# Pacing of the decode-sample value steps against the prompt attention stages in the shared interleaving schedule

A Trainium2 kernel in raw Bass, reviewed for correctness before it was run.

## The reference

~~~python
import math
import jax
import jax.numpy as jnp
from jax import lax
import numpy as np
D_MODEL = 1024
BATCH = 1
SEQ = 512
DEPTH = 1
DEC_BATCH = 8
DEC_SEQ = 1
PAST_LEN = 4096
PAGE_SIZE = 128
MIX_WIDTH = D_MODEL
ATTN_WIDTH = MIX_WIDTH // 2
CONV_CH = MIX_WIDTH - ATTN_WIDTH
DIFF_HEADS = 4
V_DIM = ATTN_WIDTH // DIFF_HEADS
QK_DIM = V_DIM // 2
QK_COLS = DIFF_HEADS * 2 * QK_DIM
IN_COLS = 2 * QK_COLS + ATTN_WIDTH + 2 * CONV_CH
CONV_K = 31
ROPE_THETA = 10000.0
Q_BLOCK = 128
N_EXPERTS = 32
TOP_K = 4
D_FF = D_MODEL
SWIGLU_LIMIT = 7.0
SWIGLU_ALPHA = 1.702
EPS = 1e-6
NEG = -1e30
kernel_name = "hymba_conformer_diffattn_moe_step"
def _rmsnorm(x, w):
    xf = x.astype(jnp.float32)
    y = xf * lax.rsqrt(jnp.mean(xf * xf, axis=-1, keepdims=True) + EPS)
    return (y * w.astype(jnp.float32)).astype(x.dtype)
def _layernorm(x, g, b):
    xf = x.astype(jnp.float32)
    mu = jnp.mean(xf, axis=-1, keepdims=True)
    xc = xf - mu
    y = xc * lax.rsqrt(jnp.mean(xc * xc, axis=-1, keepdims=True) + EPS)
    return (y * g.astype(jnp.float32) + b.astype(jnp.float32)).astype(x.dtype)
def _rope(x, pos):
    half = QK_DIM // 2
    inv = jnp.power(ROPE_THETA, -jnp.arange(half, dtype=jnp.float32) / half)
    ang = pos[:, None] * inv[None, :]
    cos = jnp.cos(ang)[None, :, None, None, :]
    sin = jnp.sin(ang)[None, :, None, None, :]
    xf = x.astype(jnp.float32)
    x1, x2 = xf[..., :half], xf[..., half:]
    return jnp.concatenate([x1 * cos - x2 * sin, x2 * cos + x1 * sin], axis=-1).astype(x.dtype)
def _project(x, pos, norm1_w, w_in, q_norm_w, k_norm_w):
    B, S, _ = x.shape
    h = _rmsnorm(x, norm1_w)
    p = h @ w_in
    q = p[..., :QK_COLS].reshape(B, S, DIFF_HEADS, 2, QK_DIM)
    k = p[..., QK_COLS:2 * QK_COLS].reshape(B, S, DIFF_HEADS, 2, QK_DIM)
    v = p[..., 2 * QK_COLS:2 * QK_COLS + ATTN_WIDTH].reshape(B, S, DIFF_HEADS, V_DIM)
    ua = p[..., IN_COLS - 2 * CONV_CH:IN_COLS - CONV_CH]
    ub = p[..., IN_COLS - CONV_CH:]
    u = ua * jax.nn.sigmoid(ub)
    q = _rope(_rmsnorm(q, q_norm_w), pos)
    k = _rope(_rmsnorm(k, k_norm_w), pos)
    return q, k, v, u
def _lambda(lq1, lk1, lq2, lk2, lam_init):
    f = jnp.float32
    return (jnp.exp(jnp.sum(lq1.astype(f) * lk1.astype(f)))
            - jnp.exp(jnp.sum(lq2.astype(f) * lk2.astype(f))) + lam_init)
def _scores(q, k):
    s = jnp.einsum('bqhcd,bkhcd->bhcqk', q, k, preferred_element_type=jnp.float32)
    return s * (QK_DIM ** -0.5)
def _diff_weights(s, lam):
    p = jax.nn.softmax(s, axis=-1)
    return p[:, :, 0] - lam * p[:, :, 1]
def _diff_attn_prompt(q, k, v, lam):
    B, S = q.shape[0], q.shape[1]
    nb = S // Q_BLOCK
    qb = jnp.moveaxis(q.reshape(B, nb, Q_BLOCK, DIFF_HEADS, 2, QK_DIM), 1, 0)
    vf = v.astype(jnp.float32)
    kpos = jnp.arange(S)
    def block(args):
        qblk, i = args
        qpos = i * Q_BLOCK + jnp.arange(Q_BLOCK)
        s = jnp.where(kpos[None, :] <= qpos[:, None], _scores(qblk, k), NEG)
        a = _diff_weights(s, lam)
        return jnp.einsum('bhqk,bkhd->bqhd', a, vf)
    o = lax.map(block, (qb, jnp.arange(nb)))
    return jnp.moveaxis(o, 0, 1).reshape(B, S, DIFF_HEADS, V_DIM)
def _diff_attn_sample(q, k_new, v_new, k_past, v_past, lam):
    sq = q.shape[1]
    n_past = k_past.shape[1]
    causal = jnp.arange(sq)[None, :] <= jnp.arange(sq)[:, None]
    s = jnp.concatenate([_scores(q, k_past), jnp.where(causal, _scores(q, k_new), NEG)], axis=-1)
    a = _diff_weights(s, lam)
    o_past = jnp.einsum('bhqk,bkhd->bqhd', a[..., :n_past], v_past.astype(jnp.float32))
    o_new = jnp.einsum('bhqk,bkhd->bqhd', a[..., n_past:], v_new.astype(jnp.float32))
    return o_past + o_new
def _diff_head_out(o, subln_w, lam_init, dtype):
    B, S = o.shape[0], o.shape[1]
    o = _rmsnorm(o, subln_w) * (1.0 - lam_init)
    return o.reshape(B, S, ATTN_WIDTH).astype(dtype)
def _conv_mixer(u_ext, conv_w, conv_b, ln_g, ln_b):
    y = lax.conv_general_dilated(u_ext, conv_w[:, None, :].astype(u_ext.dtype),
                                 window_strides=(1,), padding='VALID',
                                 dimension_numbers=('NWC', 'WIO', 'NWC'),
                                 feature_group_count=CONV_CH)
    y = y + conv_b.astype(y.dtype)
    return jax.nn.silu(_layernorm(y, ln_g, ln_b))
def _moe(h, router_w, router_b, w_gate_up, b_gate_up, w_down, b_down):
    T, D = h.shape
    logits = (h @ router_w).astype(jnp.float32) + router_b.astype(jnp.float32)
    top_vals, top_idx = lax.top_k(logits, TOP_K)
    gates = jax.nn.softmax(top_vals, axis=-1)
    n_assign = T * TOP_K
    blk = max(8, min(256, n_assign // N_EXPERTS))
    n_blocks = -(-n_assign // blk) + N_EXPERTS
    flat_e = top_idx.reshape(-1).astype(jnp.int32)
    order = jnp.argsort(flat_e)
    sorted_e = flat_e[order]
    tok = (order // TOP_K).astype(jnp.int32)
    counts = jnp.bincount(flat_e, length=N_EXPERTS).astype(jnp.int32)
    padded = (counts + blk - 1) // blk * blk
    pad_end = jnp.cumsum(padded)
    pad_start = pad_end - padded
    start = jnp.cumsum(counts) - counts
    dest = pad_start[sorted_e] + jnp.arange(n_assign, dtype=jnp.int32) - start[sorted_e]
    row_tok = jnp.zeros((n_blocks * blk,), jnp.int32).at[dest].set(tok)
    xs = h[row_tok].reshape(n_blocks, blk, D)
    blk_e = jnp.minimum(jnp.searchsorted(pad_end, jnp.arange(n_blocks, dtype=jnp.int32) * blk,
                                         side='right'), N_EXPERTS - 1)
    def expert_block(args):
        xb, e = args
        gu = xb @ w_gate_up[e] + b_gate_up[e]
        g = jnp.minimum(gu[:, :D_FF], SWIGLU_LIMIT)
        u = jnp.clip(gu[:, D_FF:], -SWIGLU_LIMIT, SWIGLU_LIMIT)
        act = (u + 1) * g * jax.nn.sigmoid(SWIGLU_ALPHA * g)
        return act @ w_down[e] + b_down[e]
    ys = lax.map(expert_block, (xs, blk_e)).reshape(n_blocks * blk, D)
    contrib = ys[dest].astype(jnp.float32) * gates.reshape(-1)[order][:, None]
    return jax.ops.segment_sum(contrib, tok, num_segments=T).astype(h.dtype)
def _layer_tail(x, attn, conv, w_out, norm2_w, router_w, router_b, w_gate_up, b_gate_up, w_down, b_down):
    B, S, D = x.shape
    x = x + jnp.concatenate([attn, conv], axis=-1) @ w_out
    h = _rmsnorm(x, norm2_w).reshape(B * S, D)
    return x + _moe(h, router_w, router_b, w_gate_up, b_gate_up, w_down, b_down).reshape(B, S, D)
def setup_inputs(seed: int = 0) -> dict:
    key = jax.random.key(seed)
    it = iter(list(jax.random.split(key, 32)))
    f32 = jnp.float32
    def nrm(shape, scale):
        return scale * jax.random.normal(next(it), shape, f32)
    n_pages = PAST_LEN // PAGE_SIZE
    n_used = DEC_BATCH * n_pages
    n_phys = n_used + max(1, n_used // 4)
    x_prompt = nrm((BATCH, SEQ, D_MODEL), 1.0)
    x_sample = nrm((DEC_BATCH, DEC_SEQ, D_MODEL), 1.0)
    cache_k = nrm((DEPTH, n_phys, PAGE_SIZE, DIFF_HEADS, 2, QK_DIM), 1.0)
    cache_v = nrm((DEPTH, n_phys, PAGE_SIZE, DIFF_HEADS, V_DIM), 1.0)
    state_conv = nrm((DEPTH, DEC_BATCH, CONV_K - 1, CONV_CH), 0.5)
    page_table = jax.random.permutation(next(it), n_phys)[:n_used].reshape(DEC_BATCH, n_pages).astype(jnp.int32)
    return {
        "x_prompt": x_prompt,
        "x_sample": x_sample,
        "cache_k": cache_k,
        "cache_v": cache_v,
        "state_conv": state_conv,
        "page_table": page_table,
        "norm1_w": 1.0 + nrm((DEPTH, D_MODEL), 0.02),
        "w_in": nrm((DEPTH, D_MODEL, IN_COLS), D_MODEL ** -0.5),
        "q_norm_w": 1.0 + nrm((DEPTH, QK_DIM), 0.02),
        "k_norm_w": 1.0 + nrm((DEPTH, QK_DIM), 0.02),
        "lambda_q1": nrm((DEPTH, QK_DIM), 0.1),
        "lambda_k1": nrm((DEPTH, QK_DIM), 0.1),
        "lambda_q2": nrm((DEPTH, QK_DIM), 0.1),
        "lambda_k2": nrm((DEPTH, QK_DIM), 0.1),
        "subln_w": 1.0 + nrm((DEPTH, V_DIM), 0.02),
        "conv_w": nrm((DEPTH, CONV_K, CONV_CH), CONV_K ** -0.5),
        "conv_b": nrm((DEPTH, CONV_CH), 0.01),
        "conv_ln_g": 1.0 + nrm((DEPTH, CONV_CH), 0.02),
        "conv_ln_b": nrm((DEPTH, CONV_CH), 0.01),
        "w_out": nrm((DEPTH, MIX_WIDTH, D_MODEL), MIX_WIDTH ** -0.5),
        "norm2_w": 1.0 + nrm((DEPTH, D_MODEL), 0.02),
        "router_w": nrm((DEPTH, D_MODEL, N_EXPERTS), D_MODEL ** -0.5),
        "router_b": nrm((DEPTH, N_EXPERTS), 0.01),
        "w_gate_up": nrm((DEPTH, N_EXPERTS, D_MODEL, 2 * D_FF), D_MODEL ** -0.5),
        "b_gate_up": nrm((DEPTH, N_EXPERTS, 2 * D_FF), 0.01),
        "w_down": nrm((DEPTH, N_EXPERTS, D_FF, D_MODEL), D_FF ** -0.5),
        "b_down": nrm((DEPTH, N_EXPERTS, D_MODEL), 0.01),
    }
def reference(x_prompt, x_sample, cache_k, cache_v, state_conv, page_table, norm1_w, w_in,
              q_norm_w, k_norm_w, lambda_q1, lambda_k1, lambda_q2, lambda_k2, subln_w,
              conv_w, conv_b, conv_ln_g, conv_ln_b, w_out, norm2_w, router_w, router_b,
              w_gate_up, b_gate_up, w_down, b_down):
    bs, ss = x_sample.shape[0], x_sample.shape[1]
    n_past = page_table.shape[1] * cache_k.shape[2]
    pos_p = jnp.arange(x_prompt.shape[1], dtype=jnp.float32)
    pos_s = n_past + jnp.arange(ss, dtype=jnp.float32)
    xp, xs = x_prompt, x_sample
    kp_l, vp_l, cp_l, ks_l, vs_l, cs_l = [], [], [], [], [], []
    for l in range(DEPTH):
        lam_init = 0.8 - 0.6 * math.exp(-0.3 * l)
        lam = _lambda(lambda_q1[l], lambda_k1[l], lambda_q2[l], lambda_k2[l], lam_init)
        tail = (w_out[l], norm2_w[l], router_w[l], router_b[l], w_gate_up[l], b_gate_up[l], w_down[l], b_down[l])
        conv_p = (conv_w[l], conv_b[l], conv_ln_g[l], conv_ln_b[l])
        q, k, v, u = _project(xp, pos_p, norm1_w[l], w_in[l], q_norm_w[l], k_norm_w[l])
        attn = _diff_head_out(_diff_attn_prompt(q, k, v, lam), subln_w[l], lam_init, xp.dtype)
        u_ext = jnp.pad(u, ((0, 0), (CONV_K - 1, 0), (0, 0)))
        conv = _conv_mixer(u_ext, *conv_p)
        xp = _layer_tail(xp, attn, conv, *tail)
        kp_l.append(k)
        vp_l.append(v)
        cp_l.append(u_ext[:, -(CONV_K - 1):])
        q, k, v, u = _project(xs, pos_s, norm1_w[l], w_in[l], q_norm_w[l], k_norm_w[l])
        k_past = cache_k[l][page_table].reshape(bs, n_past, DIFF_HEADS, 2, QK_DIM)
        v_past = cache_v[l][page_table].reshape(bs, n_past, DIFF_HEADS, V_DIM)
        attn = _diff_head_out(_diff_attn_sample(q, k, v, k_past, v_past, lam), subln_w[l], lam_init, xs.dtype)
        u_ext = jnp.concatenate([state_conv[l].astype(u.dtype), u], axis=1)
        conv = _conv_mixer(u_ext, *conv_p)
        xs = _layer_tail(xs, attn, conv, *tail)
        ks_l.append(k)
        vs_l.append(v)
        cs_l.append(u_ext[:, -(CONV_K - 1):])
    new_k_prompt = jnp.stack(kp_l)
    new_v_prompt = jnp.stack(vp_l)
    new_conv_prompt = jnp.stack(cp_l)
    new_k_sample = jnp.stack(ks_l)
    new_v_sample = jnp.stack(vs_l)
    new_conv_sample = jnp.stack(cs_l)
    return (xp, xs, new_k_prompt, new_v_prompt, new_conv_prompt, new_k_sample, new_v_sample, new_conv_sample)
_drawn_inputs = setup_inputs
def setup_inputs(seed=0):
    import zlib
    import numpy as np
    out = dict(_drawn_inputs(seed))
    spreads = {}
    factors = {'b_gate_up': 8.0, 'b_down': 8.0}
    for name, (base, spread) in spreads.items():
        noise = np.random.default_rng([zlib.crc32(name.encode()), seed]).standard_normal(out[name].shape)
        drawn = base * np.exp(spread * noise) if base else spread * noise
        out[name] = jnp.asarray(drawn.astype(out[name].dtype))
    for name, factor in factors.items():
        out[name] = (out[name] * factor).astype(out[name].dtype)
    return out
~~~

## The kernel before

This version passed the check below.

Parts that the change does not touch are left out, as marked.

~~~python
import math
import numpy as np
import concourse.bass as bass
from concourse import mybir
from contextlib import ExitStack
P = 128
D = 1024
KT = D // P
SEQ, NB = 512, 8
TOK = SEQ + NB
TILES = SEQ // P
H, C, QD, VD = 4, 2, 64, 128
HC = H * C
AW = H * VD
CH = 512
CT = CH // P
TAPS = 31
PAGES, PAGE = 32, 128
GP = 2
NG = PAGES // GP
RING = 4
VRING = 8
V_FEW = 32
LEAD = 4
IN_COLS = 2560
E, TOPK, F = 32, 4, 1024
PAIRS = TOK * TOPK
CAP = P
OVF = PAIRS // CAP
BLOCKS = E + OVF
TCOLS = BLOCKS + 2
UNUSED = 1 << 20
FIRST_KEY = float(1 << 16)
LIMIT, ALPHA = 7.0, 1.702
EPS = 1e-6
NEG = -1e30
SM_SCALE = QD ** -0.5
LAM_INIT = 0.8 - 0.6 * math.exp(0.0)
class Chain:
    def __init__(self, eng, sem, base=0):
        self.eng, self.sem, self.base, self.n = eng, sem, base, 0
    def link(self, ins):
        self.n += 1
        ins.then_inc(self.sem, 1)
        self.eng.wait_ge(self.sem, self.base + self.n)
def hybrid_step(nc, x_prompt, x_sample, cache_k, cache_v, state_conv, page_table, norm1_w, w_in,
                q_norm_w, k_norm_w, lambda_q1, lambda_k1, lambda_q2, lambda_k2, subln_w, conv_w,
                conv_b, conv_ln_g, conv_ln_b, w_out, norm2_w, router_w, router_b, w_gate_up,
                b_gate_up, w_down, b_down, rope_table,
                y_prompt, y_sample, new_k_p, new_v_p, new_conv_p, new_k_s, new_v_s, new_conv_s,
                h2_rows, x2_rows, y_rows, q_rows, s_new_rows, slot_table):
    fp32, bf16, i32, u32 = mybir.dt.float32, mybir.dt.bfloat16, mybir.dt.int32, mybir.dt.uint32
    ACT = mybir.ActivationFunctionType
    ALU = mybir.AluOpType
    X = mybir.AxisListType.X
    ctx = ExitStack()
    with ctx:
        def sb(name, shape, dt=fp32):
            return ctx.enter_context(nc.sbuf_tensor(name, shape, dt))
        def sem(name):
            return ctx.enter_context(nc.semaphore(name))
        SLOT = 4096
        wts = sb("wts", [P, 6 * SLOT])
        w_in_sb = wts[:, 0:5 * SLOT].rearrange("p (c k n) -> p c k n", c=5, k=KT)
        w_out_sb = wts[:, SLOT:3 * SLOT].rearrange("p (k n) -> p k n", k=KT)
        k_ring = wts[:, 5 * SLOT:6 * SLOT].rearrange("p (s g n) -> p s g n", s=RING, g=GP)
        v_ring = sb("v_ring", [P, RING, GP, AW])
        x_in = sb("x_in", [P, D])
        h_tok = sb("h_tok", [P, D])
        h_T = sb("h_T", [P, KT, P])
        qk = sb("qk", [P, 2 * AW])
        rot = sb("rot", [P, 2 * AW])
        exps = [qk[:, 0:SEQ], qk[:, SEQ:2 * SEQ]]
        a_tok = rot[:, 0:SEQ]
        a_T = rot[:, SEQ:2 * SEQ]
        o_tok = h_tok[:, 0:SEQ]
        v_tok = sb("v_tok", [P, TILES, AW])
        u_tok = sb("u_tok", [P, CH])
        q_T = sb("q_T", [P, H, SEQ])
        k_T = sb("k_T", [P, H, SEQ])
        u_T = sb("u_T", [P, CT, TAPS - 1 + SEQ])
        mix = sb("mix", [P, 2 * H * TOK])
        mix_T = mix[:, :].rearrange("p (k n) -> p k n", k=2 * H)
        h_T2 = mix[:, 0:D].rearrange("p (k n) -> p k n", k=KT)
        sext = mix[:, H * TOK:H * TOK + CT * NB * TAPS].rearrange("p (c b j) -> p c b j", c=CT, b=NB)
        norm_b = sb("norm_b", [P, D])
        norm1_T = sb("norm1_T", [P, KT])
        q_b = sb("q_b", [P, 2, AW])
        v_new = sb("v_new", [1, AW])
        s_new = sb("s_new", [1, NB * HC])
        sc = sb("sc", [P, LEAD, PAGES + 1, HC])
        ex = sb("ex", [P, PAGES + 1, HC])
        e_pad = sb("e_pad", [P, H, 32])
        rope = sb("rope", [P, TILES + 1, 2, 32])
        wqk = sb("wqk", [P, 2, QD])
        cw = sb("cw", [P, 2, 2 * QD])
        w_T = sb("w_T", [P, CT, TAPS + 1])
        zs = sb("zs", [P, CT, NB])
        conv_w_in = k_T[0:TAPS, 0, :]
        lam4 = k_T[:, 1, 0:4 * QD].rearrange("p (i n) -> p i n", i=4)
        vecs = k_T[0:16, 2, 0:P]
        state_in = q_T[0:120, 0:2, :]
        vec_T = sb("vec_T", [P, 16])
        neg_gb = sb("neg_gb", [P, 2 * CT])
        sub_w = sb("sub_w", [P, 1])
        ident = sb("ident", [P, P])
        ones = sb("ones", [P, P])
        upper = rope[:, :, :, :].rearrange("p t a n -> p (t a n)")[:, 0:P]
        cmask = sb("cmask", [P, 2, P], bf16)
        cmap = sb("cmap", [P, C, H])
        pad1 = sb("pad1", [P, 1])
        nlam = sb("nlam", [P, 1])
        eps_c = sb("eps_c", [P, 1])
        stl, stn, stp, stq, str_ = [sb(n, [P, w]) for n, w in (
            ("stl", 8), ("stn", 4), ("stp", 48), ("stq", 32), ("str_", 16))]
        ef = rope[0:1, :, :, :].rearrange("p t a n -> p (t a n)")[:, P + 128:P + 128 + TCOLS]
        ot_sq, sto = [rope[:, :, :, :].rearrange("p t a n -> p (t a n)")[:, c:c + w] for c, w in ((P, H * NB), (P + 32, 64))]
        snw = sb("snw", [P, HC])
        pmax = sb("pmax", [P, HC])
        mx = sb("mx", [HC, 1])
        dg = sb("dg", [HC, HC])
        rl = sb("rl", [P, 1])
        coef = sb("coef", [P, H])
        ot = sb("ot", [P, H * NB])
        mask32 = ot
        us = sb("us", [P, AW])
        v_samp = us[0:NB, :]
        iota_o = sb("iota_o", [P, TCOLS - E])
        pages_sb = sb("pages_sb", [1, NB * PAGES], i32)
        route = q_T[:, 2:4, :].rearrange("p a n -> p (a n)")
        onehot = route[:, 0:640].rearrange("p (t k e) -> p t k e", t=TILES + 1, k=TOPK)
        chosen = route[:, 640:800].rearrange("p (t e) -> p t e", e=E)
        gtmp = route[:, 800:928].rearrange("p (k e) -> p k e", e=E)
        r_w = k_T[:, 0, 0:KT * E].rearrange("p (k e) -> p k e", e=E)
        g_T = k_T[0:E, 0, 256:384]
        gsum = k_T[:, 0, 480:480 + E]
        cnt = k_T[:, 0, 384:480].rearrange("p (a e) -> p a e", e=E)
        r_b = sb("r_b", [P, E])
        iota_e = rope[:, :, :, :].rearrange("p t a n -> p (t a n)")[:, P + 96:P + 96 + E]
        w_T_flat = w_T[:, :, :].rearrange("p c j -> p (c j)")
        logit = w_T_flat[:, 0:E]
        top8 = w_T_flat[:, E:E + 8]
        idx8 = w_T_flat[:, E + 8:E + 16].bitcast(u32)
        idxf = w_T_flat[:, E + 16:E + 24]
        gates, rankk = [w_T_flat[:, c:c + (TILES + 1) * TOPK].rearrange("p (t k) -> p t k", k=TOPK)
                        for c in (E + 24, E + 44)]
        PS = [ctx.enter_context(nc.psum_tensor(f"bank{i}", [P, 512], fp32)) for i in range(8)]
        A, T, U, O, M, S7 = PS[0:2], PS[2:4], PS[4], PS[5], PS[6], PS[7]
        bd = q_T[0:E, 0:2, :].rearrange("p a n -> p (a n)")
        g_act, u_act, s_act, act_tok = [[q_T[:, n, :], half_row] for n, half_row in enumerate(
            (qk[:, 0:512], qk[:, 512:1024], rot[:, 0:512], rot[:, 512:1024]))]
        act_T = [k_T[:, n, :].rearrange("p (k n) -> p k n", n=P) for n in range(2)]
        y_sb = k_T[:, 2:4, :].rearrange("p a n -> p (a n)")
        xg = h_tok
        xg_by_k = h_tok[:, :].rearrange("t (p k) -> t k p", k=KT)
        hg_T = h_T
        b_split = u_T[:, :, :].rearrange("p a n -> p (a n)")[:, 0:F].bitcast(bf16)
        sel = v_tok[:, 0, 0:P // 2].bitcast(bf16)
        pick3 = v_tok[:, 0, 64:64 + E // 2].bitcast(bf16)
        slots = v_tok[:, 1, 0:TCOLS].bitcast(i32)
        slot_tok = v_tok[:, 1, 64:64 + TCOLS].bitcast(i32)
        g_idx = v_tok[:, 1, 128:129].bitcast(i32)
        y_idx = v_tok[:, 1, 129:130].bitcast(i32)
        e_tab = v_tok[0:1, 1, 192:192 + TCOLS].bitcast(i32)
        n_ovf = v_tok[0:1, 1, 250:251].bitcast(i32)
        n_tok = v_tok[0:1, 1, 256:256 + TCOLS].bitcast(i32)
        at_rank = v_tok[:, 3, :].rearrange("p (k r) -> p k r", k=TOPK)
        id_of = v_tok[:, 2, 64:64 + TOPK * E].rearrange("p (k e) -> p k e", k=TOPK)
        pair_no = v_tok[:, 2, 192:192 + (TILES + 1) * TOPK].rearrange("p (t k) -> p t k", k=TOPK)
        iota_r = v_tok[:, 2, 256:256 + CAP]
        slot_sum = v_tok[:, 2, 384:384 + E]
        slot_free = v_tok[:, 2, 416:416 + E]
        late_rank = [x_in[:, :].rearrange("p (a r) -> p a r", r=CAP),
                     q_b[:, :, :].rearrange("p a n -> p (a n)").rearrange("p (a r) -> p a r", r=CAP), at_rank]
        late_id = norm_b[:, 0:(TILES + 1) * TOPK * (TCOLS - E)].rearrange("p (a c) -> p a c", c=TCOLS - E)
        late_sum = norm_b[:, 512:512 + TCOLS - E]
        late_free = norm_b[:, 544:544 + TCOLS - E]
        ad = norm_b[:, 600:680].rearrange("p (a n) -> p a n", a=4)
        chosen_sum = v_tok[:, 2, 448:448 + E]
        big = y_sb[:, 0:(TILES + 1) * TOPK * E].rearrange("p (t e) -> p t e", e=E)
        v_flat = v_ring[:, :, :, :].rearrange("p r g n -> p (r g n)")
        b_stage = wts[0:96, 4 * SLOT:4 * SLOT + 2 * F]
        row_key, key, ahead, place = [v_tok[0:E, 1, c:c + E] for c in (320, 352, 384, 416)]
        col_key, col_e, col_n, key_e, rank_e, odd_place, place_e = [v_tok[0:E, 1, 448 + n:449 + n] for n in range(7)]
        col_tab = v_tok[0:1, 1, 460:460 + TCOLS].bitcast(i32)
        out_rows = [wts[:, u * TOPK * D:(u + 1) * TOPK * D] for u in range(TILES + 1)]
        out_acc = [v_flat[:, u * D:(u + 1) * D] for u in range(TILES)] + [q_b[:, :, :].rearrange("p a n -> p (a n)")]
        TAIL = [1, 2, 3, 4, 0]
        UNITS = H * TILES
        ALL = 1 << 20
        SCHEDULE = []
        def plan(part, *weights, values=0, both=False):
            SCHEDULE.extend((part, w, w if both else values) for w in weights)
        plan(("P", 0), *[0] * 9)
        plan(("P", 1), 0, 0)
        plan(("P", 0), 0, 0, 0)
        plan(("P", 1), 0)
        KEYS = 1.45
        for s in range(1, TILES + 1):
            if s > 1:
                plan(("P", s), KEYS, values=1 if s > 2 else 0)
            plan(("P", s - 1), KEYS if s > 1 else 0, values=1 if s > 2 else 0)
            plan(("P", s), KEYS if s > 1 else 3, values=1 if s > 2 else 0)
            if s == 1:
                plan(("C", 0), 2)
            plan(("P", s), KEYS, values=1 if s > 1 else 0)
            plan(("P", s - 1), KEYS, values=1 if s > 1 else 0)
            if s == 1:
                plan(("P", 1), 1, 1, 0, 0)
                plan(("P", 2), 0)
                plan(("P", 1), 0, 1, 2)
                plan(("P", 2), 4)
                continue
            plan(("P", s), KEYS)
            plan(("P", s), *[KEYS] * 3, values=1)
            if s < TILES:
                plan(("P", s + 1), KEYS, values=1)
            plan(("P", s), 2 * KEYS, values=1)
            plan(("P", s), *[KEYS] * 2, values=1)
            if s < TILES:
                plan(("P", s + 1), KEYS, values=1)
        plan(("P", TILES), *[KEYS] * 2, values=1)
        plan(("Q", 0), 0)
        for j in range(UNITS + 3):
            if j < UNITS:
                plan(("Q", j), 0.2, values=1)
            if j > 1 and (j - 1) % H == 0:
                plan(("N", (j - 1) // H), 0)
            if j < UNITS:
                plan(("Q", j), 0)
            if j + 1 < UNITS:
                plan(("Q", j + 1), 0)
            if 0 < j <= UNITS:
                plan(("Q", j - 1), 0)
            if j and j % H == 0:
                plan(("N", j // H), 0)
            if j < UNITS:
                plan(("Q", j), 0, values=0.7)
            if j and j % H == 0:
                plan(("N", j // H), 0, 0)
            if j > 1 and (j - 1) % H == 0:
                plan(("N", (j - 1) // H), 0, values=1)
        plan(("V", 0), *[2] * (CT + 1), both=True)
        for n in range(CT + 1):
            plan(("V", 1), 2, both=True)
            plan(("L", 0), 1, both=True)
        plan(("L", 1), 0.6, both=True)
        for n in range(4):
            plan(("W", 1), 0.6, both=True)
            plan(("L", 1), 0.6, both=True)
        for s in range(1, 3):
            for n in range(4):
                plan(("R", s), 1, values=1)
                plan(("W", s + 1), 1, values=1)
                if s == 2 and n:
                    plan(("B", 0), 0)
            plan(("R", s), 1, 1, values=1)
        for n in range(4):
            plan(("R", 3), 0, values=2)
            plan(("W", 4), 0, values=2)
        SCHEDULE.append((None, ALL, ALL))
        plan(("R", 4), 0)
        plan(("O", 0), 0, 0)
        plan(("R", 3), 0)
        plan(("R", 4), 0)
        plan(("O", 0), 0, 0, 0)
        plan(("R", 3), 0)
        plan(("R", 4), 0)
        plan(("O", 0), 0, 0)
        plan(("W", 0), 0, 0)
        plan(("R", 4), 0)
        plan(("W", 0), 0, 0)
        plan(("R", 4), 0)
        plan(("R", 0), 0)
        plan(("R", 4), 0)
        plan(("R", 0), *[0] * 5)
        USES = {"P": {1: "TT", 2: "A", 4: "A", 6: "A", 8: "A", 10: "A", 12: "TT", 13: "T"}, "C": {0: "TTTT"},
                "Q": {0: "AA", 3: "T"}, "N": {4: "T"}, "V": {n: "AATT" for n in range(CT)}, "L": {},
                "W": {0: "A", 2: "A"}, "R": {1: "TT", 5: "AA"}, "O": {}, "B": {}}
        bank_use = {"A": {}, "T": {}}
        used, stage_of = {"A": 0, "T": 0}, {}
        for part in [p for p, _k, _v in SCHEDULE if p]:
            n = stage_of.get(part, 0)
            stage_of[part] = n + 1
            for which in "AT":
                bank_use[which].setdefault(part, [])
            for which in ("T" if part == ("P", 0) and n == 13 else "" if part == ("P", 0) and n == 12
                          else USES[part[0]].get(n, "")):
                bank_use[which][part].append(used[which])
                used[which] += 1
        a_no, t_no = bank_use["A"], bank_use["T"]
        def rows_of(s):
            return NB if s == 0 else P
        def tail_no(s):
            return TAIL.index(s)
        x_rows = [x_sample[:, 0, :]] + [x_prompt[0, n * P:(n + 1) * P, :] for n in range(TILES)]
        row0 = [SEQ] + [n * P for n in range(TILES)]
        v_rows = [v_samp] + [v_tok[:, n, :] for n in range(TILES)]
        kc = cache_k[0].rearrange("n p h c d -> n p (h c d)")
        vc = cache_v[0].rearrange("n p h d -> n p (h d)")
        new_k_rows = [new_k_s[0, :, 0].rearrange("b h c d -> b (h c d)")] + \
                     [new_k_p[0, 0, n * P:(n + 1) * P].rearrange("b h c d -> b (h c d)") for n in range(TILES)]
        new_v_rows = [new_v_s[0, :, 0].rearrange("b h d -> b (h d)")] + \
                     [new_v_p[0, 0, n * P:(n + 1) * P].rearrange("b h d -> b (h d)") for n in range(TILES)]
        y_out = [y_sample[:, 0, :]] + [y_prompt[0, n * P:(n + 1) * P, :] for n in range(TILES)]
        a_full, a_free = [sem(f"a_full{n}") for n in range(2)], [sem(f"a_free{n}") for n in range(2)]
        t_full, t_free = [sem(f"t_full{n}") for n in range(2)], [sem(f"t_free{n}") for n in range(2)]
        k_full = [sem(f"k_full{n}") for n in range(RING)]
        v_full = [sem(f"v_full{n}") for n in range(VRING)]
        rows_in = [sem(f"rows_in{n}") for n in range(TILES + 1)]
        win_in = [sem(f"win_in{n}") for n in range(5)]
        w_full = [sem(f"w_full{n}") for n in range(6)]
        w_used = [sem(f"w_used{n}") for n in range(6)]
        last_full = [sem(f"last_full{n}") for n in range(2)]
        bias_split, order_done, order_placed = [sem(n) for n in ("bias_split", "order_done", "order_placed")]
        bias_hi, bias_rest = [sem(n) for n in ("bias_hi", "bias_rest")]
        y_stored, x2_back, gu_done = [sem(n) for n in ("y_stored", "x2_back", "gu_done")]
        ids_done, entry_done, entry_summed, slot_part = [sem(n) for n in (
            "ids_done", "entry_done", "entry_summed", "slot_part")]
        slots_done, late_slots_done, counts_read = [sem(n) for n in ("slots_done", "late_slots_done", "counts_read")]
        (setup_in, x_loaded, norm1_in, wout_in, norm2_in, sample_rows_out, pages_in,
         lam_in) = [sem(n) for n in ("setup_in", "x_loaded", "norm1_in", "wout_in",
                                     "norm2_in", "sample_rows_out", "pages_in", "lam_in")]
        (pool_consts, rstd_done, h_done, eb_done, ss16_done, r16_done, rot_done,
         k_out, v_out, u_out, state_out, conv_done, sample_conv_done) = [sem(n) for n in (
             "pool_consts", "rstd_done", "h_done", "eb_done", "ss16_done",
             "r16_done", "rot_done", "k_out", "v_out", "u_out", "state_out", "conv_done", "sample_conv_done")]
        (kmul_done, kred_done, pm_done, small_pe, gm_ready, sub_done, exp_done, es_done, pv_done, u_all,
         us_done, qb_in, vn_in, sn_in, cmap_done) = [sem(n) for n in (
             "kmul_done", "kred_done", "pm_done", "small_pe", "gm_ready", "sub_done", "exp_done", "es_done",
             "pv_done", "u_all", "us_done", "qb_in", "vn_in", "sn_in", "cmap_done")]
        (max_done, comb_done, o_full, squares_done, oss_done, or_done, on_done) = [sem(n) for n in (
            "max_done", "comb_done", "o_full", "squares_done", "oss_done", "or_done", "on_done")]
        (mean_done, zc_done, zsq_done, var_done, vr_done, zn_done, ez_done, mix_done, x2_done, h2_out,
         logits_done, logit_read, gexp_done, gexp_ask, gate_done, rank_done, gT_done, gT_copied,
         bd_in, rw_in, x2_out) = [sem(n) for n in (
             "mean_done", "zc_done", "zsq_done", "var_done", "vr_done", "zn_done", "ez_done", "mix_done",
             "x2_done", "h2_out", "logits_done", "logit_read", "gexp_done", "gexp_ask", "gate_done",
             "rank_done", "gT_done", "gT_copied", "bd_in", "rw_in", "x2_out")]
        (ot_done, otsq_done, otss_done, otr_done) = [sem(n) for n in ("ot_done", "otsq_done", "otss_done",
                                                                      "otr_done")]
        ex_done, kprod_done = sem("ex_done"), sem("kprod_done")
        (taps_done, fold_done, mask_done) = [sem(n) for n in ("taps_done", "fold_done", "mask_done")]
        (counts_done, late_entered, late_summed, meta_out, bias_in, gathered, y_scattered, pair_done) = [sem(n) for n in (
             "counts_done", "late_entered", "late_summed", "meta_out", "bias_in", "gathered", "y_scattered",
             "pair_done")]
        (xt_full, xt_copied, gclip_done, sig_done, act_done, at_full, at_copied, y_front, y_back,
         sel_done) = [sem(n) for n in ("xt_full", "xt_copied", "gclip_done", "sig_done",
                                       "act_done", "at_full", "at_copied", "y_front", "y_back", "sel_done")]
        act_step, dve_step, pool_step = [sem(n) for n in ("act_step", "dve_step", "pool_step")]
        block = ctx.enter_context(nc.Block())
        def after(eng, s, value):
            if isinstance(value, int) and value <= 0:
                return
            eng.wait_ge(s, value)
        def t_view(bank, n):
            return bank[:, :].rearrange("p (i n) -> p i n", n=P)[:, :, 0:n]
        def h_T_of(part):
            return h_T2 if part[0] == "P" and part[1] % 2 else h_T
        L_COLS = [(0, SEQ // 2), (SEQ // 2, SEQ // 2 + NB)]
        VAR0 = SEQ // 2 - NB
        l_sq = k_T[:, 1:4, :].rearrange("p a n -> p (a n)")[:, 0:CT * L_COLS[1][1]].rearrange("p (c n) -> p c n", c=CT)
        x2_of = [x_in, rot, x_in, rot, q_b[:, :, :].rearrange("p a n -> p (a n)")]
        def pieces(s, dst, k):
            if s:
                return [(dst, A[k % 2][:, :])]
            return [(dst[:, q * P:(q + 1) * P], A[k % 2][32 * q:32 * q + NB, 0:P]) for q in range(4)]
        def filled(full, k):
            return full[k % 2], k // 2 + 1
        V_START = 6
        V_OF_STEP = {V_START + g: (g - 1, g) if g % 2 else () for g in range(NG)}
        def groups_of(b, g):
            if g < V_START:
                b, g = b - 1, g + NG
            return [b * NG + gg for gg in V_OF_STEP[g]] if 0 <= b < NB else []
        PIECE = 512
        KEYS_ON_POOL, KEYS_SHARED = (3, 4), 80
        def on_pool(n):
            return n < KEYS_SHARED and n % KEYS_ON_POOL[1] < KEYS_ON_POOL[0]
        def first_on_pool(b):
            return next((g for g in range(NG) if on_pool(b * NG + g)), None)
        def products_on_pool(n):
            return sum(on_pool(m) for m in range(n + 1)) * GP * (AW // PIECE)
        def run_with_samples(key_step, value_step, stages):
            keys = ((b, g) for b in range(NB) for g in range(NG))
            values = ((b, g) for b in range(NB + 1) for g in range(NG if b < NB else V_START))
            due = {key_step: 0, value_step: 0}
            for part, k, v in SCHEDULE:
                if part:
                    next(stages[part], None)
                for step, steps, weight in ((key_step, keys, k), (value_step, values, v)):
                    due[step] += weight
                    while due[step] >= 1:
                        nxt = next(steps, None)
                        due[step] = due[step] - 1 if nxt else 0
                        if nxt:
                            step(*nxt)
        w_slot = [wts[:, n * SLOT:(n + 1) * SLOT] for n in range(6)]
        v_more = w_slot[0].rearrange("p (s g n) -> p s g n", s=RING, g=GP)
        V_TAIL = NB * NG - RING
        def v_of(m):
            if m >= V_TAIL:
                return k_ring[:, m - V_TAIL]
            return (v_ring if m < V_FEW or m % VRING < RING else v_more)[:, m % RING]
        def v_loaded(m):
            if m >= V_TAIL:
                return k_full[m - V_TAIL], 16 * GP * (V_TAIL // RING + 2)
            if m < V_FEW:
                return v_full[m % RING], 16 * GP * (m // RING + 1)
            r, n = m % VRING, (m - V_FEW) // VRING + 1
            return v_full[r], 16 * GP * (n + (V_FEW // RING if r < RING else 0))
        def v_before(m):
            if m < V_FEW + RING:
                return m - RING
            return m - VRING if m >= V_FEW + VRING else -1
        FOLD, HALF = 4, SEQ // 2
        ROUNDS = (TAPS + 1) // FOLD
        COLS = HALF + FOLD - 1
        tap_w = w_slot[4].rearrange("p (c j n) -> p c j n", c=CT, j=ROUNDS)
        part_sums = [w_slot[3][:, n * 4 * COLS:(n + 1) * 4 * COLS].rearrange("p (r n) -> p r n", r=4) for n in range(2)]
        def conv_banks(half, ct):
            a_ks, t_ks = a_no[("V", half)][2 * ct:2 * ct + 2], t_no[("V", half)][2 * ct:2 * ct + 2]
            return [(A, a_full, a_free, k) for k in a_ks] + [(T, t_full, t_free, k) for k in t_ks]
        CHUNK_SLOT = [0, 3, 4, 5, 1, 2]
        gu_chunk = [w_slot[CHUNK_SLOT[c]].rearrange("p (k n) -> p k n", k=2) for c in range(4)]
        first_gu = gu_chunk[0:2] + [v_flat.rearrange("p (k n) -> p k n", k=2),
                                    mix[:, 0:SLOT].rearrange("p (k n) -> p k n", k=2)]
        OUT_ORDER = [TILES] + list(range(TILES))
        last_dn = [w_slot[CHUNK_SLOT[c]].rearrange("p (k n) -> p k n", k=4) for c in range(2)]
        dn_chunk = [w_slot[CHUNK_SLOT[4 + c]].rearrange("p (k n) -> p k n", k=4) for c in range(2)]
        @block.sync
        def _(sp):
            sp.dma_start(x_in[0:NB, :], x_rows[0]).then_inc(x_loaded, 16)
            sp.dma_start(norm1_T[:, :], norm1_w[0].rearrange("(p k) -> p k", p=P)).then_inc(norm1_in, 16)
            for c in range(5):
                cols = slice(c * 512, (c + 1) * 512)
                sp.dma_start(w_in_sb[:, c], w_in[0, :, cols].rearrange("(p k) n -> p k n", p=P)
                             ).then_inc(win_in[c], 16)
# ... lines 439 to 574 left out
        def _(pool):
            V = Chain(pool, pool_step)
# ... lines 577 to 702 left out
        def _(act):
            V = Chain(act, act_step)
# ... lines 705 to 1048 left out
            TB = [PS[6], PS[7]]
# ... lines 1050 to 1068 left out
        def _(pe):
# ... lines 1070 to 1354 left out
            TB = [PS[6], PS[7]]
# ... lines 1356 to 1487 left out
        def _(dve):
            V = Chain(dve, dve_step)
# ... lines 1490 to 1815 left out
            STEPS = 7
# ... lines 1817 to 1931 left out
_INS = ["x_prompt", "x_sample", "cache_k", "cache_v", "state_conv", "page_table", "norm1_w", "w_in", "q_norm_w",
        "k_norm_w", "lambda_q1", "lambda_k1", "lambda_q2", "lambda_k2", "subln_w", "conv_w", "conv_b", "conv_ln_g",
        "conv_ln_b", "w_out", "norm2_w", "router_w", "router_b", "w_gate_up", "b_gate_up", "w_down", "b_down"]
_OUTS = [(1, 512, 1024), (8, 1, 1024), (1, 1, 512, 4, 2, 64), (1, 1, 512, 4, 128), (1, 1, 30, 512),
# ... lines 1936 to 1942 left out
def kernel(**inputs):
# ... lines 1944 to 1949 left out
    for name in _INS:
        a = _np.ascontiguousarray(inputs[name])
        arrays[f"in_{name}"] = a
        args.append(nc.dram_tensor(f"in_{name}", a.shape, _mybir.dt.from_np(a.dtype), kind="ExternalInput").ap())
# ... lines 1954 to 1956 left out
    args.append(nc.dram_tensor("rope_table", table.shape, fp32, kind="ExternalInput").ap())
    for i, shape in enumerate(_OUTS):
        args.append(nc.dram_tensor(f"out_{i}", shape, fp32, kind="ExternalOutput").ap())
    for name, shape, dt in (("h2_rows", (TOK, D), fp32), ("x2_rows", (TOK, D), fp32), ("y_rows", (PAIRS, D), fp32),
                            ("q_rows", (NB, AW), fp32), ("s_new_rows", (NB, HC), fp32),
                            ("slot_table", (P * TCOLS, 1), i32)):
        args.append(nc.dram_tensor(name, shape, dt, kind="Internal").ap())
# ... lines 1964 to 1967 left out
~~~

## The change

The kernel interleaves the paged-cache attention of the eight samples with the prompt's stages through one `SCHEDULE`, which every engine walks in the same order. Each entry advances a prompt stage and adds fractional credit to the key steps (scores) and the value steps (softmax and weighted values). The change raises the value credit at one stage of each prompt attention unit from 0.7 to 1.2. More of the value work then runs beside the prompt attention and less is left for the convolution, output projection and routing stages.

~~~diff
--- before.py
+++ after.py
@@ -234,9 +234,9 @@
                 plan(("Q", j - 1), 0)
             if j and j % H == 0:
                 plan(("N", j // H), 0)
             if j < UNITS:
-                plan(("Q", j), 0, values=0.7)
+                plan(("Q", j), 0, values=1.2)
             if j and j % H == 0:
                 plan(("N", j // H), 0, 0)
             if j > 1 and (j - 1) % H == 0:
                 plan(("N", (j - 1) // H), 0, values=1)
~~~

## The check

The check is the build for the chip, then a run in the instruction-level simulator with its race detector on. The run must end, and the outputs must be finite and agree with the reference within bounds. The ways it can end:

A. it passes
B. a data race: two accesses to the same memory (SBUF, PSUM or DRAM) that nothing orders, a PSUM bank conflict among them
C. a semaphore race: a wait that different increments can meet, or an increment or clear that is not ordered with a wait and can change what the wait sees
D. deadlock or hang: instructions wait on each other for ever, whether the build finds the cycle, the simulator stops, or the run times out
E. NaN or inf turns up in an output or on the way
F. wrong values: finite, but they differ from the reference by more than the check allows
G. a read of memory that was never written or still holds another tile's data, or an access out of bounds
H. the build refuses the kernel: no space, an operand or instruction that the hardware rules do not allow, or a check of the builder such as low-precision accumulation
I. the chip stops the program with an error

## The review, before the run

The edit touches no buffer, shape or semaphore. It changes only the order in which `run_with_samples` emits instructions on each engine, so the question is whether that order still respects every dependency.

**What a value step needs.** Values run as (b, g). `groups_of` puts batch b's first weighted-value groups at (b, 7), because `V_START = 6` and only odd offsets carry groups. The tail of batch b-1 occupies (b, 0..5).

The early steps (b, 0..5) are therefore the natural place for batch b's softmax: `pmax`, the transpose, `mx`/`dg`, the broadcast and the subtract. The maximum covers all of `sc` for that batch, so all 16 key steps of b must come first. If the maximum sits at offset g0, value index 16b+g0 must follow key index 16b+15. The key count must then lead the value count by at least 15-g0. Keys are emitted before values within one entry.

**Credit up to the Q stages (unchanged).**
- s=1 ends at 16.9 keys and 0 values.
- s=2 ends at 38.65 and 10.
- s=3 ends at 60.4 and 23.
- s=4 plus the trailing `plan(("P", TILES), *[KEYS] * 2, values=1)` ends at 82.15 and 36.

**Q stages (16 units).** Keys gain 16×0.2 = 3.2, giving 85.35.
- Before: values gain 16 + 16×0.7 + 4 = 31.2, giving 67.2 and a lead of 18.15. This covers 15 even with g0 = 0.
- After: values gain 16 + 19.2 + 4 = 39.2, giving 75.2 and a lead of 10.15. This suffices only if g0 is at least 5.

**First bad batch.** Value step (4, 0) is index 64 and needs 80 keys; 82 are already issued, so it is safe. The `("V", 0)` entries add 2 to both counts:
- 87.35 / 77.2
- 89.35 / 79.2
- 91.35 / 81.2, which issues value index 80 = (5, 0) with only 91 keys issued out of 96
- 93.35 / 83.2
- 95.35 / 85.2, which issues up to (5, 4) while key index 95 is still missing

Key 95 appears only at the first `("V", 1)` entry. Equal weights keep the deficit, so batch 6 (index 96 with 107 keys, needing 112) and batch 7 meet it too. The final `(None, ALL, ALL)` drain comes too late to help.

**Consequence.** All engines follow the same order. The natural guard on the maximum is a completed-reduction count such as `kred_done`. DVE would then wait for increments from its own later instructions, or from another engine's steps that in turn need DVE. Nothing can satisfy that wait. Without such a guard, the maximum would read scores of batch b-4 still in the `LEAD = 4` ring, giving a race or wrong values. The `Chain` class shows that this kernel waits explicitly even within one engine, so the blocking wait is much likelier.

**Checked and found safe.**
- The `sc` ring: faster values only free its slots sooner.
- PSUM bank numbering: `bank_use` is computed from part order, which did not change.
- Total steps: the generators still give 128 key and 134 value steps, and the drain entry remains.
- Value slots: `v_of`, `v_loaded` and `v_before` depend on the group number, not on the schedule position.
- Layouts, dtypes and arithmetic are untouched.

**Least trusted place.** It is the order of value step (5, 0) against key steps 91–95 in the `("V", 0)` stages. The bodies of the step functions are not shown. Only a softmax starting at (b, 5) would escape, which fits poorly with the six-step offset.

Chances: A 9%, B 4%, C 1%, D 80%, E 1%, F 3%, G 1%, H 1%, I 0%.

Forecast: D

## The result

The version deadlocked.

~~~text
DeadlockException: Deadlock detected!
simulate(): machine quiescent with 7 timeline(s) still parked — deadlock:
  core 0 I-10336: parked on SemWait { wait: SyncWait { sync_type: semaphore, id: 181, ant_name: Some("kred_done"), wait_mode: sem_ge_imm, wait_value: Some(96), wait_reg: None }, receive_overhead_ns: 11 }
  core 0 I-2872: parked on SemWait { wait: SyncWait { sync_type: semaphore, id: 181, ant_name: Some("kred_done"), wait_mode: sem_ge_imm, wait_value: Some(92), wait_reg: None }, receive_overhead_ns: 0 }
  core 0 I-4704: parked on SemWait { wait: SyncWait { sync_type: semaphore, id: 211, ant_name: Some("h2_out"), wait_mode: sem_ge_imm, wait_value: Some(80), wait_reg: None }, receive_overhead_ns: 8 }
  core 0 I-5542: parked on SemWait { wait: SyncWait { sync_type: semaphore, id: 230, ant_name: Some("fold_done"), wait_mode: sem_ge_imm, wait_value: Some(4), wait_reg: None }, receive_overhead_ns: 4 }
  core 0 I-7256: parked on DeviceAcquire { device: Engine { engine: PE, component: WAIT_STAGE }, role: OTHER, parts: DeviceParts { mask: 65535, mode: 0 } }
  core 0 I-7256: parked on SemWait { wait: SyncWait { sync_type: semaphore, id: 182, ant_name: Some("pm_done"), wait_mode: sem_ge_imm, wait_value: Some(6), wait_reg: None }, receive_overhead_ns: 29 }
  core 0 I-7258: parked on DeviceAcquire { device: Engine { engine: PE, component: WAIT_STAGE }, role: OTHER, parts: DeviceParts { mask: 65535, mode: 0 } }
  Core 0: DVE waits for an instruction of its own.
  The program has branches, so an instruction said to be still to come may never run.
  Core 0: DVE is stuck at I-10336 (EventSemaphore, just before kernel.py:1766): kred_done (Sem181) is 91 and must be >= 96. DVE I-10341 (TensorReduce, kernel.py:1495) would add 1, but comes 3 instructions after this wait, on the same engine; 36 more instructions would add to it.
  Core 0: PL is stuck at I-4704 (EventSemaphore, just before kernel.py:663): h2_out (Sem211) is 0 and must be >= 80. ACT I-5655 (DMACopy, kernel.py:965) would add 16, but comes 68 instructions after I-5542, where ACT is stuck; 4 more instructions would add to it.
  Core 0: ACT is stuck at I-5542 (EventSemaphore, just before kernel.py:862): fold_done (Sem230) is 3 and must be >= 4. PE I-7283 (Matmult, kernel.py:1199) would add 1, but comes 23 instructions after I-7256, where PE is stuck; 4 more instructions would add to it.
[cut]
~~~

## The repair

A later version passed the same check. Against the failing version:

~~~diff
--- before.py
+++ after.py
@@ -229,27 +229,27 @@
             if j < UNITS:
                 plan(("Q", j), 0)
             if j + 1 < UNITS:
                 plan(("Q", j + 1), 0)
             if 0 < j <= UNITS:
                 plan(("Q", j - 1), 0)
             if j and j % H == 0:
                 plan(("N", j // H), 0)
             if j < UNITS:
-                plan(("Q", j), 0, values=1.2)
+                plan(("Q", j), 0, values=0.9)
             if j and j % H == 0:
                 plan(("N", j // H), 0, 0)
             if j > 1 and (j - 1) % H == 0:
                 plan(("N", (j - 1) // H), 0, values=1)
-        plan(("V", 0), *[2] * (CT + 1), both=True)
+        plan(("V", 0), *[2.5] * (CT + 1), values=1.6)
         for n in range(CT + 1):
-            plan(("V", 1), 2, both=True)
-            plan(("L", 0), 1, both=True)
+            plan(("V", 1), 2.5, values=1.6)
+            plan(("L", 0), 1.2, values=1)
         plan(("L", 1), 0.6, both=True)
         for n in range(4):
             plan(("W", 1), 0.6, both=True)
             plan(("L", 1), 0.6, both=True)
         for s in range(1, 3):
             for n in range(4):
                 plan(("R", s), 1, values=1)
                 plan(("W", s + 1), 1, values=1)
                 if s == 2 and n:
~~~

## Which parts matter

Each of these was run through the same check:

- only the part of the repair at lines 238 to 238 (from `plan(("Q", j), 0, values=1.2)`) of the failing version: passed the check
- only the part of the repair at lines 243 to 246 (from `plan(("V", 0), *[2] * (CT + 1), both=True)`) of the failing version: deadlocked, as before

## Why

**The fault.** The line `plan(("Q", j), 0, values=1.2)` lets the value steps get too close behind the key steps. A value step then waits for key reductions that the same engine has not yet reached in its own program. No count, buffer or semaphore was altered, only the emission order.

**The arithmetic.** Each entry adds its weights, and `run_with_samples` issues key steps before value steps within an entry.
- When the `P` stages end, the credits are 82.15 keys and 36 values.
- The sixteen units add 16 × 0.2 = 3.2 keys, giving 85.35.
- They add 16 + 16 × 1.2 + 4 = 39.2 values, giving 75.2. With 0.7 the total was 67.2.
- `plan(("V", 0), *[2] * (CT + 1), both=True)` adds 2 to each, five times. The first entries reach 87.35 / 77.2, 89.35 / 79.2 and 91.35 / 81.2.

The third entry therefore issues key steps up to 91 in number. It then issues the 81st value step, which is index 80 = (5, 0). Batch 5 needs 6 × 16 = 96 key steps.

**The message agrees.** It says `kred_done (Sem181) is 91 and must be >= 96`. One addition follows the wait and "36 more" instructions would add to the count; 91 + 1 + 36 = 128, the total number of key steps. The 91 also places the wait at step (5, 0). A wait at (5, 1) would be issued in the next entry, after 93 keys.

**Code order on DVE.** The wait I-10336 comes first. The `TensorReduce` I-10341, which would raise the count to 92, comes three instructions later on the same engine. DVE waits for itself.

PE is parked on `pm_done` at 6, which fits the sixth batch's maximum. ACT waits for a PE matmul behind that point, and Pool (`PL`) waits for an ACT DMA behind ACT's stuck point. These are consequences of the DVE stall.

**What repairs it.** The change to `values=0.9` alone passed. It gives 36 + 16 + 14.4 + 4 = 70.4 values against 85.35 keys.
- After five `("V", 0)` entries the credits are 95.35 / 80.4, so (5, 0) is not yet issued.
- The first `("V", 1)` entry reaches 97.35 / 82.4, and (5, 0) follows 97 keys.
- (6, 0) is issued at 112.15 / 97.2, with exactly the 112 keys it needs.
- (7, 0) is issued after all 128 keys.

This part removes the self-wait; it does not hide it. The margin at batch 6 is zero steps.

The other part alone still deadlocked. With 1.2 kept, its weights of 2.5 and 1.6 give 92.85 / 80.0 after three `("V", 0)` entries and 95.35 / 81.6 after four. Step (5, 0) is then issued with 95 keys, one short. In the full repair those lines add slack: (6, 0) comes at 122.75 / 97.8. They are not needed to pass.

**Not settled.** The body of the value step is left out, so the link from `pm_done` to DVE's maximum is inferred. The engine parked at I-2872 on `kred_done` >= 92 is not named in the printed text. The message for the run of the second part is not printed. Nothing in the printed schedule code enforces the lead between keys and values; a later change of weights could bring the fault back.

## On a chip

Yes, it would hang: the wait precedes, in DVE's own program, the instruction that would raise the count, so no timing can satisfy it. This rests on the tool's ordering of I-10336 and I-10341, and on the Trainium skill's page "Debugging Trainium Hangs", which lists unsatisfiable semaphore waits as a cause of kernel hangs. No chip run is shown.

## The review in hindsight

The review was right. The deciding step was to turn fractional credits into whole issued steps, entry by entry, down to "91.35 / 81.2, which issues value index 80 = (5, 0) with only 91 keys issued out of 96". The tool reported exactly 91 and 96. The review also named `kred_done` as the likely guard and DVE waiting on its own later instructions as one of two forms the stall could take. Both held, although the bodies that would confirm them are left out.

One caution applies to the rule it states first, a lead of at least 15-g0. That holds for whole steps at the moment of issue. Read on fractional totals it would reject 0.9, whose lead is 14.95 and which passed alone. The review did not rest its verdict on that figure; it went on to count the steps.

## What to carry to other kernels

When a change alters only the pacing of two interleaved streams, find the fixed distance that one must keep ahead of the other and recount it at every batch boundary. Count whole issued steps at the entry where the consumer is emitted, with the order inside the entry; a fractional lead at the end of a phase can mislead. On an engine that runs its program in order, a wait that needs an increment from an instruction the engine reaches only after that wait can never be met. Following stages that advance both streams equally keep the deficit, so a fault set up in one phase can strike in the next.
